# A change to a kernel

A Trainium2 kernel in raw Bass. Each change is traced through the code before it is run; then its result is given, and at the end why.

## The inputs

From the reference program:

~~~python
D_MODEL = 1024
BATCH = 1
SEQ = 1024
DEPTH = 1
DEC_BATCH = 8
DEC_SEQ = 8
PAST_LEN = 1024
PAGE_SIZE = 128
HEAD_DIM = 64
HEADS_PER_GROUP = 4
GROUPS = ((128, 1), (512, 4), (2048, 16))
N_GROUPS = 3
N_ATT_HEADS = N_GROUPS * HEADS_PER_GROUP
ATT_W = N_ATT_HEADS * HEAD_DIM
ATT_OUT_W = HEADS_PER_GROUP * HEAD_DIM
CONV_W = D_MODEL // 2
CONV_K = 3
D_FF = 4 * D_MODEL
N_BUCKETS = 32
MAX_DISTANCE = 2048
BLOCK = 128
EPS = 1e-6
SCALE = HEAD_DIM ** -0.5
SPLITS = (ATT_W, ATT_W, ATT_W, CONV_W, CONV_W, CONV_W, D_MODEL, D_MODEL)
PROJ_W = 3 * ATT_W + 3 * CONV_W + 2 * D_MODEL
kernel_name = "hybrid_dilated_attn_gated_conv_step"
_drawn_inputs = setup_inputs
def setup_inputs(seed: int = 0) -> dict:
    key = jax.random.key(seed)
    ks = jax.random.split(key, 20)
    f32 = jnp.float32
    n = lambda k, shape, s: jax.random.normal(k, shape, f32) * s
    wb = [min(win, PAST_LEN) for win, _ in GROUPS]
    return {
        "x_prompt": n(ks[0], (BATCH, SEQ, D_MODEL), 1.0),
        "x_sample": n(ks[1], (DEC_BATCH, DEC_SEQ, D_MODEL), 1.0),
        "cache_kv_g0": n(ks[2], (DEPTH, DEC_BATCH, wb[0], 2, HEADS_PER_GROUP, HEAD_DIM), 1.0),
        "cache_kv_g1": n(ks[3], (DEPTH, DEC_BATCH, wb[1], 2, HEADS_PER_GROUP, HEAD_DIM), 1.0),
        "cache_kv_g2": n(ks[4], (DEPTH, DEC_BATCH, wb[2], 2, HEADS_PER_GROUP, HEAD_DIM), 1.0),
        "state_conv": n(ks[5], (DEPTH, DEC_BATCH, CONV_K - 1, CONV_W), 1.0),
        "w_in": n(ks[6], (DEPTH, D_MODEL, PROJ_W), D_MODEL ** -0.5),
        "w_att_out": n(ks[7], (DEPTH, ATT_OUT_W, D_MODEL), ATT_OUT_W ** -0.5),
        "w_conv_out": n(ks[8], (DEPTH, CONV_W, D_MODEL), CONV_W ** -0.5),
        "w_o": n(ks[9], (DEPTH, D_MODEL, D_MODEL), D_MODEL ** -0.5),
        "conv_w": n(ks[10], (DEPTH, CONV_K, CONV_W), CONV_K ** -0.5),
        "conv_b": n(ks[11], (DEPTH, CONV_W), 0.02),
        "rel_bias": n(ks[12], (N_BUCKETS, N_ATT_HEADS), 0.5),
        "norm_mix": 1.0 + n(ks[13], (DEPTH, D_MODEL), 0.05),
        "norm_mlp": 1.0 + n(ks[14], (DEPTH, D_MODEL), 0.05),
        "w_ff1": n(ks[15], (DEPTH, D_MODEL, D_FF), D_MODEL ** -0.5),
        "w_ff2": n(ks[16], (DEPTH, D_FF, D_MODEL), D_FF ** -0.5),
        "norm_final": 1.0 + n(ks[17], (D_MODEL,), 0.05),
    }
def setup_inputs(seed=0):
    import zlib
    import numpy as np
    out = dict(_drawn_inputs(seed))
    spreads = {}
    factors = {'conv_b': 5.296}
    for name, (base, spread) in spreads.items():
        noise = np.random.default_rng([zlib.crc32(name.encode()), seed]).standard_normal(out[name].shape)
        drawn = base * np.exp(spread * noise) if base else spread * noise
        out[name] = __import__('jax').numpy.asarray(drawn.astype(out[name].dtype))
    for name, factor in factors.items():
        out[name] = (out[name] * factor).astype(out[name].dtype)
    return out
~~~

## The kernel

This version passes the check below. Parts that the changes do not touch are left out, as marked.

~~~python
from contextlib import ExitStack
import numpy as np
import concourse.bass as bass
from concourse import mybir
F32 = mybir.dt.float32
F32R = mybir.dt.float32r
ACT = mybir.ActivationFunctionType
ALU = mybir.AluOpType
AX_X = mybir.AxisListType.X
ds = bass.ds
P = 128
D = 1024
KD = D // P
# ... lines 14 to 16 left out
TOK = SEQ + SAMP
# ... lines 18 to 22 left out
CONV_W = 512
FC = CONV_W // P
# ... lines 25 to 30 left out
CH = ((0, 352), (352, 368), (720, 368))
# ... lines 32 to 34 left out
CH_LAST = ((0, 384), (384, 384), (768, 320))
FIRST, FIRST_TILES = 768, 6
# ... lines 37 to 39 left out
S_QKV, S_PROMPT, S_SAMPLE, S_GATE, S_OUT, S_MLP = 0, 18, 30, 46, 62, 70
NG_F, KF = 8, 4
HALF, HT = TOK // 2, TOK // 4
# ... lines 43 to 50 left out
FIRST_ORDER = [(0, 0), (1, 0), (0, 1), (1, 1)] + [(j, c) for j in range(2, KD) for c in range(2)]
FIRST_POS = {jc: n + 1 for n, jc in enumerate(FIRST_ORDER)}
# ... lines 53 to 76 left out
def key_products(g, half):
# ... lines 78 to 81 left out
        out.append((lo - 1, lo, 1))
    for n in range(lo, hi):
        wide = n + 1 < hi and prev[n + 1]
        out.append((n, n, 2 if wide else 1))
    return out
Y_BANKS = [(3, 4), (5, 7), (3, 4), (5, 7), (3, 4), (5, 7), (3, 4), (5, 7), (1, 2)]
Y_TURNED = list(range(1, 13)) + [13, 16, 14, 17, 15, 18]
class Step:
    def __init__(self, c, *terms):
        self.c, self.terms, self.p = c, terms, c % 2
        self.s, self.before = c, c // 2
        for factor, reg in terms:
            self.s = reg * factor + self.s
            self.before = reg * (factor // 2) + self.before
    def __add__(self, n):
        return Step(self.c + n, *self.terms)
def flat(ap):
    return ap.rearrange("p o t -> p (o t)")
def above_zero(value):
    return not isinstance(value, int) or value > 0
def wait_apart(eng, tab_in, *waits):
    values = [v if isinstance(v, int) else eng.compute_val(v) for _, v in waits]
# ... lines 104 to 107 left out
def build(nc, x_p, x_s, ckv, state, w_in, w_att, w_conv, w_o, conv_w, conv_b, rel_bias, g_mix,
# ... lines 109 to 112 left out
    RA, RB, RC, RW, RD = 0, 69632, 139264, 174080, 198656
    xhi = at("xhi", [P, KD, TOK], RA, F32R)
    xlo = at("xlo", [P, KD, TOK], RA + 34816, F32R)
    mhi = at("mhi", [P, KD, TOK], RA, F32R)
# ... lines 117 to 141 left out
    bhi = at("bhi", [P, FC, TOK], RC, F32R)
    blo = at("blo", [P, FC, TOK], RC + 17408, F32R)
# ... lines 144 to 162 left out
    ones = at("ones", [P, P], RD + 7776)
    ssqa = at("ssqa", [P, TOK], RD + 8288)
# ... lines 165 to 197 left out
    sga = at("sga", [P, KD, TOK], RB + 17408)
    ml = [at(f"ml{p}", [P, TOK], off) for p, off in enumerate((RB, RD + 3008))]
    yT = at("yT", [P, KD, TOK], RB + 17408)
    sqf = [at(f"sqf{p}", [P, TOK], RA + 32768 + 4352 * p) for p in range(2)]
    ssf = at("ssf", [P, TOK], RA + 41472)
# ... lines 203 to 205 left out
    banks8 = es.enter_context(nc.psum_tensor("bank", [P, 8, 512], F32))
    bank = [banks8[:, i, :] for i in range(8)]
# ... lines 208 to 221 left out
    w_hi, w_lo, ready = sem("weights_hi"), sem("weights_lo"), sem("chunk_ready")
    taken = [sem(f"chunk{c}_taken") for c in range(3)]
    id_in, tab_in, gb_in, x_in = sem("identity_in"), sem("tables_in"), sem("g_mix_in"), [sem(f"x_in{t}") for t in range(TILES)]
    root_warm, set_p, gb_pe, gb_c = sem("root_table_loaded"), sem("constants_set"), sem("g_mix_spread"), sem("g_mix_copied")
# ... lines 226 to 241 left out
    q_zero, k_in, q_in, v_in = sem("q_zeroed"), sem("sample_keys_in"), sem("sample_queries_in"), sem("sample_values_in")
# ... lines 243 to 250 left out
    res_pe, res_d = sem("residual_turned"), sem("residual_copied")
    m_d, m_hi, m_lo = sem("mixed"), sem("m_hi"), sem("m_lo")
    sq_a, sqa_p, h_hi, h_lo = sem("x2_squares"), sem("squares_added"), sem("h_hi"), sem("h_lo")
    n2_pe, r2_d = sem("norm2_sum"), sem("norm2")
# ... lines 255 to 258 left out
    u_hi, u_lo, u_done, s_sum = sem("unit_hi"), sem("unit_lo"), sem("unit_multiplied"), sem("weight_sums")
    p1_a, ev = sem("first_product_copied"), sem("products_added")
    f_a, f_hi, f_lo = sem("relu_squared"), sem("f_hi"), sem("f_lo")
    y_pe, y_t, y_d = sem("mlp_chunk"), sem("mlp_chunk_taken"), sem("mlp_added")
    xr_ld, xr_st = [sem(f"tile_loaded{i}") for i in range(4)], [sem(f"tile_stored{i}") for i in range(2)]
    gf_in, yT_d, sqf_a, ssf_p = sem("g_final_in"), sem("y_weighted"), sem("y_squares"), sem("y_squares_added")
    yn_pe, yn_d, yr_a = sem("y_norms"), sem("y_rstd"), sem("y_root")
# ... lines 266 to 282 left out
    def two(b0):
        return banks8[:, b0:b0 + 2, 0:HT]
# ... lines 285 to 294 left out
        t0, n = CH[c]
# ... lines 296 to 308 left out
    def out_copy(g, half):
        dil = GROUPS[g][1]
        src = bank[5][:, :]
# ... lines 312 to 433 left out
        def sequence_loads(b, last=False):
# ... lines 435 to 565 left out
    def _(pe):
        def chunk(st_, nk, c, hi, lo, tile_wait=None, k0=0, k1=None):
            if k0 == 0:
                if c == 0:
                    pe.wait_ge(w_lo, st_.s + 1)
                if above_zero(st_.s):
                    pe.wait_ge(taken[c], st_.s)
            t0, n = CH[c]
            for k in range(k0, k1 or nk):
                if tile_wait:
                    tile_wait(k)
                a, b = hi[:, k, t0:t0 + n], lo[:, k, t0:t0 + n]
                pe.matmul(bank[c][:, 0:n], wh[st_.p][:, k, :], a, start=(k == 0), stop=False)
                pe.matmul(bank[c][:, 0:n], wh[st_.p][:, k, :], b, start=False, stop=False)
                last = pe.matmul(bank[c][:, 0:n], wl[st_.p][:, k, :], a, start=False, stop=(k == nk - 1))
            if k1 in (None, nk):
                last.then_inc(ready, 1)
# ... lines 583 to 617 left out
        def turn(kv, k, grp):
            if grp == 0:
                pe.wait_ge(stg_a, kv + 7)
                for c in range(3):
                    pe.wait_ge(taken[c], kv + 7)
                pe.wait_ge(bt_a, 3)
                pe.wait_ge(const_d, 2)
            wait_apart(pe, tab_in, (tm_a if grp == 1 else tm_d, kv if grp == 1 else kv * 2))
            for i in range(4 * grp, min(4 * grp + 4, TILES)):
                w = rows_of(i)
                last = pe.transpose(bank[3 + grp][0:w, (i % 4) * P:(i % 4) * P + P], stg[k % 2][:, i * P:i * P + w], ident[:])
            last.then_inc(tm_pe, 1)
# ... lines 630 to 634 left out
        pe.wait_ge(set_p, 1)
# ... lines 636 to 646 left out
        chunk(Step(1), KD, 1, xhi, xlo)
        pe.wait_ge(x_lo, 18)
        chunk(Step(0), KD, 2, xhi, xlo)
        chunk(Step(1), KD, 2, xhi, xlo)
        for c in range(3):
            chunk(Step(2), KD, c, xhi, xlo)
            tables(c)
        chunk(Step(3), KD, 0, xhi, xlo)
        tables(None)
        for c in (1, 2):
            chunk(Step(3), KD, c, xhi, xlo)
# ... lines 658 to 671 stand in the diff
            pe.wait_ge(s_d, i * 16 + (32 * g + 4 * j))
            for n in (2 * j, 2 * j + 1):
# ... lines 674 to 696 left out
        def values(g, i, half):
# ... lines 698 to 702 left out
            for n, (key, q0, nq) in enumerate(key_products(g, half)):
# ... lines 704 to 711 left out
            pe.transpose(bank[6][0:32, 0:P], st[:].rearrange("p h k -> p (h k)"), ident[:]).then_inc(pt_pe, 1)
        def pair(g, i, first=False):
# ... lines 714 to 719 stand in the diff
                chunk(st0, KD, 1, xhi, xlo)
                scores(g, i, 1)
                chunk(st0, KD, 2, xhi, xlo)
            else:
                scores(g, i, 0)
                chunk(st0, KD, 0, xhi, xlo)
                scores(g, i, 1)
                chunk(st0, KD, 1, xhi, xlo)
            scores(g, i, 2)
            turn_probs(g, i, 0)
            if first:
# ... lines 731 to 744 left out
        pair(0, 0, first=True)
# ... lines 746 to 758 left out
        def turn_keys(b, j):
            if j == 0:
                pe.wait_ge(k_in, b * 64 + 64)
            pe.wait_ge(kt_a if j % 2 == 0 else kt_d, b * 3 + j // 2)
            for n, (hp, tile) in enumerate(KEYS[j]):
                last = pe.transpose(bank[6 + j % 2][:, n * P:(n + 1) * P], kvc[:, tile, hp * P:(hp + 1) * P], ident[:])
            last.then_inc(kt_pe, 1)
# ... lines 766 to 809 left out
                last = pe.matmul(bank[4][:, 32 * hp:32 * hp + 32], osn[:, hp * P:(hp + 1) * P], fold[:], start=True, stop=True)
            last.then_inc(so_pe, 1)
# ... lines 812 to 821 stand in the diff
                chunk(st0, FC, 0, bhi, blo)
                turn_sample_out(b - 1)
                turn_keys(b, 2)
                turn_keys(b, 3)
                chunk(st0, FC, 1, bhi, blo)
                turn_keys(b, 4)
                chunk(st0, FC, 2, bhi, blo)
            sample_scores(b)
            chunk(st0 + 1, KD, 0, xhi, xlo, k1=4)
            turn_maxima(b)
            chunk(st0 + 1, KD, 0, xhi, xlo, k0=4)
            chunk(st0 + 1, KD, 1, xhi, xlo)
# ... lines 834 to 840 stand in the diff
        pe.wait_ge(pt_d, 24)
        pe.wait_ge(o_a, 6)
        sample(0)
        with pe.Fori(1, NB_S) as b:
            sample(b)
        def gate(i, p):
            st_ = Step(S_GATE + 2 * p, (4, i))
            chunk(st_, KD, 0, xhi, xlo)
            if isinstance(i, int) and p == 0:
# ... lines 850 to 853 left out
            pe.wait_ge(res_d, i * 6 + 3 * p)
# ... lines 855 to 874 left out
        with pe.Fori(1, 4) as i:
            for p in range(2):
                for c in range(3):
                    chunk(Step(S_OUT + p, (2, i)), KD, c, mhi, mlo)
# ... lines 879 to 884 left out
        def unit(g, l, operand, b0, fresh=True):
            pe.wait_ge(u_lo, unit_at(g, l) + 1)
            for c in range(2):
# ... lines 888 to 896 stand in the diff
                                             fresh and k == 0, k == KF - 1)
            last.then_inc(u_done, 1)
        def up_pair(g, q):
            n, l0 = pair_at(g, q), 7 * q
            first = isinstance(g, int) and g == 0
            bA, bB, bC, bD = (4, 6, 0, 2) if first else (0, 2, 4, 6)
            if first:
                pe.wait_ge(f_a, 1)
            else:
                pe.wait_ge(f_a, n * 8 + 5)
                if q == 0:
                    pe.wait_ge(y_t, (g - 1) * 24 + DOWN_POS[(6, 2)])
# ... lines 909 to 912 left out
            elif q == 0:
                pe.wait_ge(y_t, g * 24)
# ... lines 915 to 920 left out
            if first:
# ... lines 922 to 928 left out
            unit(g, l0 + 5, hall[:, B21], bA, fresh=False)
            pe.wait_ge(ev, n * 5 + 3)
            unit(g, l0 + 6, hall[:, B22], bD, fresh=False)
        def down(g):
            first = isinstance(g, int) and g == 0
            used = ((4, 5, 6), (7, 2, 3)) if first else ((0, 1, 2), (3, 4, 5))
            for j, c in DOWN_ORDER:
                l = 14 + j
# ... lines 937 to 949 stand in the diff
                    last = pe.matmul(out, ul[p][:, k, :], a, start=False, stop=(k == KF - 1))
# ... lines 951 to 962 stand in the diff
        plain_unit(5, (B11, B12), 0, True)
        plain_unit(6, (B21, B22), 0, False)
        up_pair(0, 1)
        down(0)
        with pe.Fori(1, NG_F - 1) as g:
            up_pair(g, 0)
            up_pair(g, 1)
# ... lines 970 to 978 stand in the diff
                last = pe.matmul(out[:, 0:n], ll[:, j, k, :], a, start=False, stop=(k == KF - 1))
            return last
        def turn_y(t, ks):
            w = rows_of(t)
            for k in ks:
                last = pe.transpose(bank[Y_BANKS[t][k // 4]][0:w, k % 4 * P:k % 4 * P + P], yT[:, k, t * P:t * P + w], ident[:])
                if k in (3, KD - 1):
                    last.then_inc(yt_pe, 1)
        def sums(tiles, out, of, start, stop):
            for t in tiles:
                last = pe.matmul(out[0:rows_of(t), t:t + 1], of[:, t * P:t * P + rows_of(t)], one[:],
                                 start=(start and t == tiles[0]), stop=stop, skip_group_check=True)
            return last
# ... lines 992 to 1003 stand in the diff
                pe.wait_ge(yT_d, 2 * KD)
                if t >= 2:
                    pe.wait_ge(yt_a, t - 1)
                    pe.wait_ge(yt_d, t - 1)
                turn_y(t, range(KD))
# ... lines 1009 to 1021 stand in the diff
            if t < 8:
# ... lines 1023 to 1025 left out
        pe.wait_ge(sqf_a, 2 * KD)
        sums(range(FIRST_TILES, TILES), bank[0], sqf[1], False, True).then_inc(yn_pe, 1)
        pe.wait_ge(y_t, 184 + KD)
        pe.wait_ge(yT_d, 3 * KD)
        for t in range(FIRST_TILES, TILES):
            turn_y(t, range(4, KD))
    @block.scalar
    def _(act):
        def split_hi(st_, nk):
            act.wait_ge(w_raw[st_.p], st_.before * 16 + 16)
            if above_zero(st_.s * 3 - 3):
                act.wait_ge(ready, st_.s * 3 - 3)
            act.activation(wh[st_.p][:, 0:nk, :], wr[st_.p][:, 0:nk, :], ACT.Copy).then_inc(w_hi, 1)
        def chunk_in(st_, c):
            act.wait_ge(ready, st_.s * 3 + (c + 1))
        act.wait_ge(set_p, 3)
# ... lines 1042 to 1052 left out
        def split_x_hi(t):
            w = rows_of(t)
            for half in range(2):
                n = 2 * t + half
                act.wait_ge(x_pe, n + 1)
                act.activation(xhi[:, 4 * half:4 * half + 4, t * P:t * P + w],
                               bank[3 + n % 4][:].rearrange("p (k t) -> p k t", k=4)[:, :, 0:w], ACT.Copy).then_inc(x_hi, 1)
        def stage_first(s, c, count):
            act.wait_ge(ready, count)
            if c == 0:
                act.activation(*stage_chunk(s, 0, 0), ACT.Copy).then_inc(taken[0], 1)
                return
            act.activation(*stage_chunk(s, 0, 2), ACT.Copy).then_inc(stg_a, 1)
            act.activation(stg[s][:, SEQ:TOK], bank[2][:, SEQ - CH[2][0]:CH[2][1]], ACT.Copy).then_inc(taken[2], 1)
# ... lines 1067 to 1188 left out
        for g in range(NG):
# ... lines 1190 to 1194 left out
            with act.Fori(0, 2) as i:
                st0, st1 = (Step(S_PROMPT + 4 * g + p, (2, i)) for p in range(2))
# ... lines 1197 to 1228 left out
        def keys_act(b, j):
# ... lines 1230 to 1233 left out
            else:
                act.activation(kTs[:, :, 0:P], bank[6][:, 0:256].rearrange("p (k c) -> p k c", k=2), ACT.Copy).then_inc(kt_a, 1)
# ... lines 1236 to 1239 left out
        def combined_hi(n):
            act.wait_ge(cf_st, 48)
            act.wait_ge(cm_d, n * 3 + 3)
            act.activation(athi[:, :, ds(n * P, P)], cS[:], ACT.Copy).then_inc(at_hi, 1)
        def sample_out(b):
            act.wait_ge(so_pe, b + 1)
            for h in range(NH):
                half, hp = 64 * (h % 2), h // 2
                act.activation(ats[half:half + 64, hp, ds(b * T_S, T_S)],
                               bank[4][half:half + 64, 32 * hp + 8 * h:32 * hp + 8 * h + 8], ACT.Copy).then_inc(ats_a, 1)
        def sample(b):
            st0 = Step(S_SAMPLE, (2, b))
# ... lines 1252 to 1256 left out
            act.activation(bb[:, 0:352], bank[0][:, 0:352], ACT.Copy).then_inc(taken[0], 1)
# ... lines 1258 to 1262 left out
            act.activation(bb[:, 720:TOK], bank[2][:, 0:368], ACT.Copy).then_inc(taken[2], 1)
# ... lines 1264 to 1271 left out
            for c, (t0, n) in enumerate(CH):
                chunk_in(st0 + 1, c)
                act.activation(sg[:, t0:t0 + n], bank[c][:, 0:n], ACT.Sigmoid).then_inc(taken[c], 1)
# ... lines 1275 to 1278 left out
            act.wait_ge(mb_d, b * 3 + 3)
            act.dma_start(d_m[ds(b, 1)].rearrange("o p t -> (o p) t"), bb[:]).then_inc(m_st, 16)
# ... lines 1281 to 1286 stand in the diff
            if isinstance(i, int) and p == 0:
                sample_out(NB_S - 1)
                combined_hi(NB_S - 1)
                act.wait_ge(ats_a, 32)
                act.activation(athi[:, :, SEQ:TOK], ats[:], ACT.Copy).then_inc(at_hi, 1)
            if p == 1:
                act.wait_ge(m_st, 16 * NB_S)
# ... lines 1294 to 1311 stand in the diff
                act.wait_ge(ready, 3 * (S_MLP - 4 + l))
            elif l >= 16:
                act.wait_ge(y_pe, g * 24 + DOWN_POS[(l - 16, 2)])
            elif l < 2:
                act.wait_ge(y_pe, (g - 1) * 24 + DOWN_POS[(6 + l, 2)])
            else:
                act.wait_ge(u_done, up_at(g, l - 2) + 1)
            act.activation(uh[(l - 3) % 2][:], src[:], ACT.Copy).then_inc(u_hi, 1)
        def up_hi(g, q, i):
            n = pair_at(g, q)
            loaded = g * 64 + 16 * (q + 1)
            src, *wait = ((uraw[A11], r_in[A11], loaded), (s2, s_sum, n * 4 + 2), (uraw[A21], s_sum, n * 4 + 3),
                          (s1, s_sum, n * 4 + 1), (uraw[A22], r_in[A22], loaded), (uraw[A12], r_in[A12], loaded),
                          (uraw[A12], s_sum, n * 4 + 4))[i]
            unit_hi(g, 7 * q + i, src, *wait)
# ... lines 1327 to 1329 left out
        def chain(e, parity, tile, half, src=None):
            r = rel[parity]
            if src is not None:
                if above_zero(e - 1):
                    act.wait_ge(f_lo, e - 1)
                act.activation(split2(r[:]), src, ACT.Relu).then_inc(f_a, 1)
            else:
                act.activation(r[:], r[:], ACT.Relu).then_inc(f_a, 1)
            act.wait_ge(f_a, e * 2 + 1)
            act.activation(r[:], r[:], ACT.Square).then_inc(f_a, 1)
            act.wait_ge(f_a, e * 2 + 2)
            act.activation(chain_out(fhi, tile, half), r[:], ACT.Copy).then_inc(f_hi, 1)
        def chain_12(g, q):
            n = pair_at(g, q)
            act.wait_ge(ev, n * 5 + 5)
            chain(n * 4 + 7, 1, 2 * q, 1)
        def up_act(g, q):
            n, l0 = pair_at(g, q), 7 * q
# ... lines 1348 to 1354 stand in the diff
                act.wait_ge(h_lo, 2 * KD)
            else:
                act.wait_ge(ev, n * 5)
            act.wait_ge(u_done, up_at(g, l0) + 1)
            act.activation(split2(u2[:]), two(bA), ACT.Copy).then_inc(p1_a, 1)
# ... lines 1360 to 1363 left out
            chain(n * 4 + 4, 0, 2 * q + 1, 1)
# ... lines 1365 to 1373 left out
            act.wait_ge(u_done, up_at(g, l0 + 5) + 1)
# ... lines 1375 to 1381 left out
        def last_hi(j):
            slot = DOWN_SLOT[j % 4]
            act.wait_ge(r_in[slot], (NG_F - 1) * 64 + 16 * (j // 4 + 3))
            act.wait_ge(u_done, up_at(NG_F - 1, 11) + 1)
            act.activation(lh[:, j], uraw[slot][:], ACT.Copy).then_inc(u_hi, 1)
        for j in range(KD):
# ... lines 1388 to 1392 left out
            for c in range(3):
                act.wait_ge(taken[c], st_.s + 1)
            act.activation(h_blocks(j % 2, 0, j // 2), halves(x2[:, j, :]), ACT.Copy, scale=g2c[:, j:j + 1]).then_inc(h_hi, 1)
            wait_apart(act, tab_in, (sqa_p, j))
            act.activation(sq2[:], x2[:, j, :], ACT.Square).then_inc(sq_a, 1)
            if j:
                act.wait_ge(x2_st[(j - 1) % 2], 16 * ((j - 1) // 2 + 1))
                act.wait_ge(h_lo, j)
                act.activation(x2[:, j - 1, :], x2[:, j - 1, :], ACT.Copy, scale=g2c[:, j - 1:j]).then_inc(h_scaled, 1)
        def t_parts(n):
            k = T_ORDER[n]
            act.wait_ge(t_d, 4 * k + 4)
            for m in range(2):
                act.activation(tall[:, 2 * m:2 * m + 2, 0, k, :], halves(x2[:, 2 * k + m, :]), ACT.Copy).then_inc(h_hi, 1)
# ... lines 1407 to 1411 left out
        act.activation(x2[:, KD - 1, :], x2[:, KD - 1, :], ACT.Copy, scale=g2c[:, KD - 1:KD]).then_inc(h_scaled, 1)
# ... lines 1413 to 1415 left out
        act.wait_ge(u_done, 2)
        act.wait_ge(r2_d, 3)
        act.wait_ge(h_lo, KD + 2)
        chain(0, 0, 0, 0, two(4))
# ... lines 1420 to 1428 stand in the diff
            up_act(g, 0)
            up_act(g, 1)
            down_act(g)
        up_act(NG_F - 1, 0)
        up_act(NG_F - 1, 1)
# ... lines 1434 to 1442 stand in the diff
            act.wait_ge(yt_pe, Y_TURNED[2 * t])
            if t >= 3:
                act.wait_ge(y_st[t % 3], 16 * (t // 3))
            act.activation(yt[t % 3][0:w, 0:512], bank[banks[0]][0:w, :], ACT.Copy,
# ... lines 1447 to 1449 left out
        chain_12(NG_F - 1, 1)
# ... lines 1451 to 1454 left out
        for j in range(KD):
            if j == 2:
                act.wait_ge(yn_d, 1)
                act.activation(rst[:, 1, 0:FIRST_TILES], rst[:, 0, 0:FIRST_TILES], ACT.Sqrt).then_inc(yr_a, 1)
# ... lines 1459 to 1465 left out
        act.activation(rst[:, 1, FIRST_TILES:TILES], rst[:, 0, FIRST_TILES:TILES], ACT.Sqrt).then_inc(yr_a, 1)
# ... lines 1467 to 1470 left out
    def _(dve):
        f32 = lambda ap: ap.bitcast(F32)
        def split_lo(st_, nk):
            dve.wait_ge(w_hi, st_.s + 1)
            dve.tensor_tensor(wl[st_.p][:, 0:nk, :], wr[st_.p][:, 0:nk, :], f32(wh[st_.p][:, 0:nk, :]),
                              ALU.subtract).then_inc(w_lo, 1)
        def chunk_in(st_, c):
            dve.wait_ge(ready, st_.s * 3 + (c + 1))
        def rstd(sem_d, base, sem_a, roots, sl):
# ... lines 1480 to 1487 left out
            dve.scalar_tensor_tensor(r, y, 1.5, r, ALU.add, ALU.mult).then_inc(sem_d, 1)
# ... lines 1489 to 1620 left out
        for g in range(NG):
# ... lines 1622 to 1630 left out
            with dve.Fori(0, 2) as i:
                st0, st1 = (Step(S_PROMPT + 4 * g + p, (2, i)) for p in range(2))
# ... lines 1633 to 1705 left out
        def sample(b):
            st0 = Step(S_SAMPLE, (2, b))
# ... lines 1708 to 1740 left out
            dve.tensor_reduce(sr[:, 4, 0:32], over(sr[:, 3, :]), AX_X, ALU.add).then_inc(al_d, 1)
# ... lines 1742 to 1761 left out
        def gate_dve(i, p):
            j = i * 2 + p
            st_ = Step(S_GATE + 2 * p, (4, i))
            split_lo(st_ + 1, 2)
            if isinstance(i, int) and i + p == 0:
# ... lines 1767 to 1769 left out
                dve.tensor_tensor(atlo[:, :, SEQ:TOK], ats[:], f32(athi[:, :, SEQ:TOK]), ALU.subtract).then_inc(at_lo, 1)
            for k in range(3):
# ... lines 1772 to 1781 stand in the diff
                dve.tensor_tensor(g, bank[c][:, 0:n], g, ALU.mult).then_inc(taken[c], 1)
        def add_convolution(i, p):
            st_, j = Step(S_GATE + 2 * p + 1, (4, i)), i * 2 + p
            for c in range(3):
                dve.wait_ge(taken[c], st_.s + 1)
            dve.wait_ge(mix_in[p], i * 16 + 16)
            g = col(sga, j, KD, 0, TOK)
            dve.tensor_tensor(g, g, ml[p][:], ALU.add).then_inc(m_d, 1)
        def m_split_lo(j):
            dve.wait_ge(m_hi, j + 1)
            dve.tensor_tensor(mlo[:, j, :], sga[:, j, :], f32(mhi[:, j, :]), ALU.subtract).then_inc(m_lo, 1)
        for p in range(2):
            gate_dve(0, p)
            mixed(0, p)
            add_convolution(0, p)
        with dve.Fori(1, 3) as i:
            for p in range(2):
                gate_dve(i, p)
                mixed(i, p)
                add_convolution(i, p)
        gate_dve(3, 0)
# ... lines 1803 to 1810 stand in the diff
        for j in range(5, KD):
            m_split_lo(j)
        def unit_lo(g, l, src):
            p = (l - 3) % 2
            dve.wait_ge(u_hi, unit_at(g, l) + 1)
            dve.tensor_tensor(ul[p][:], src[:], f32(uh[p][:]), ALU.subtract).then_inc(u_lo, 1)
# ... lines 1817 to 1820 left out
        def last_lo(j):
            dve.wait_ge(u_hi, unit_at(NG_F - 1, 14 + j) + 1)
            dve.tensor_tensor(ll[:, j], uraw[DOWN_SLOT[j % 4]][:], f32(lh[:, j]), ALU.subtract).then_inc(u_lo, 1)
        def sum_1(g, q):
# ... lines 1825 to 1829 left out
            dve.tensor_tensor(s1[:], uraw[A21][:], uraw[A22][:], ALU.add).then_inc(s_sum, 1)
# ... lines 1831 to 1841 left out
        def chain_lo(e, parity, tile, half):
            dve.wait_ge(f_hi, e + 1)
            dve.tensor_tensor(chain_out(flo, tile, half), rel[parity][:], f32(chain_out(fhi, tile, half)),
                              ALU.subtract).then_inc(f_lo, 1)
        def add_products(g, l, b0, src, out):
            dve.wait_ge(u_done, up_at(g, l) + 1)
            dve.tensor_tensor(split2(out[:]), two(b0), split2(src[:]), ALU.add).then_inc(ev, 1)
        def add_12(g, q):
            n = pair_at(g, q)
            dve.wait_ge(f_lo, n * 4 + 6)
            add_products(g, 7 * q + 6, 2 if isinstance(g, int) and g == 0 else 6, u2, rel[1])
        def inverse_squares(c):
            t0, n = CH[c]
            dve.wait_ge(r2_d, c + 1)
            dve.reciprocal(r2b[:, t0:t0 + n], r2b[:, t0:t0 + n]).then_inc(r2_d, 1)
        def up_dve(g, q):
            n, l0 = pair_at(g, q), 7 * q
            first = isinstance(g, int) and g == 0
            bB, bC, bD = (6, 0, 2) if first else (2, 4, 6)
# ... lines 1861 to 1867 stand in the diff
                inverse_squares(0)
            dve.wait_ge(p1_a, n + 1)
            add_products(g, l0 + 1, bB, u2, u2)
            up_lo(g, q, 3)
            dve.wait_ge(ev, n * 5 + 1)
            add_products(g, l0 + 2, bC, u2, u3)
            up_lo(g, q, 4)
            dve.wait_ge(ev, n * 5 + 2)
            dve.wait_ge(f_lo, n * 4 + 3)
            add_products(g, l0 + 3, bD, u3, rel[0])
            up_lo(g, q, 5)
            sum_4(g, q)
            chain_lo(n * 4 + 4, 0, 2 * q + 1, 1)
            dve.wait_ge(f_lo, n * 4 + 4)
# ... lines 1882 to 1885 left out
            chain_lo(n * 4 + 5, 1, 2 * q + 1, 0)
# ... lines 1887 to 1889 left out
            elif isinstance(g, int) and g == NG_F - 1:
                last_lo(0)
            else:
                down_lo(g, 0)
            chain_lo(n * 4 + 6, 0, 2 * q, 0)
        def mlp_add(g, j, c):
            first = isinstance(g, int) and g == 0
            used = ((4, 5, 6), (7, 2, 3)) if first else ((0, 1, 2), (3, 4, 5))
            pos = DOWN_POS[(j, c)]
            t0, n = CH[c]
            if c == 0:
                dve.wait_ge(xr_ld[j % 4], g * 32 + 16 * (j // 4 + 1))
            dve.wait_ge(y_pe, g * 24 + pos)
            if above_zero(g * 24 + (pos - 1)):
                dve.wait_ge(y_d, g * 24 + (pos - 1))
            dve.tensor_tensor(acc[:, 0:n], bank[used[j % 2][c]][:, 0:n], r2b[:, t0:t0 + n], ALU.mult).then_inc(y_t, 1)
            dve.wait_ge(y_t, g * 24 + pos)
            x = xring[:, j % 4, t0:t0 + n]
            dve.tensor_tensor(x, acc[:, 0:n], x, ALU.add).then_inc(y_d, 1)
        def down_dve(g):
            add_12(g, 1)
            down_lo(g, 1)
            chain_lo(pair_at(g, 1) * 4 + 7, 1, 2, 1)
            for j, c in DOWN_ORDER:
                if isinstance(g, int) and g == 0 and j == 0:
                    if c:
                        inverse_squares(c)
                    dve.wait_ge(r2_d, c + 4)
                mlp_add(g, j, c)
                if c == 2 and j < 6:
                    down_lo(g, j + 2)
                if c == 2 and j == 6:
                    up_lo(g + 1, 0, 0)
                    sum_1(g + 1, 0)
                    sums_23(g + 1, 0)
        def token_sums(k):
            b1, b2 = x2[:, 2 * k, :], x2[:, 2 * k + 1, :]
            first, second = slice(0, HALF), slice(HALF, TOK)
            dve.wait_ge(h_scaled, 2 * k + 2)
            dve.tensor_tensor(b1[:, first], b1[:, second], b1[:, first], ALU.subtract).then_inc(t_d, 1)
# ... lines 1930 to 1932 left out
            dve.tensor_tensor(b2[:, second], b2[:, second], b1[:, first], ALU.subtract).then_inc(t_d, 1)
            dve.wait_ge(t_d, 4 * k + 3)
            dve.tensor_tensor(b2[:, first], b2[:, first], b2[:, second], ALU.subtract).then_inc(t_d, 1)
        dve.wait_ge(res_d, 24)
        for j in range(KD):
# ... lines 1938 to 1942 left out
            for c, (t0, n) in enumerate(CH):
                chunk_in(st_, c)
                x = x2[:, j, t0:t0 + n]
                dve.tensor_tensor(x, bank[c][:, 0:n], x, ALU.add).then_inc(taken[c], 1)
# ... lines 1947 to 1957 left out
        def mean_squares():
            for c, (t0, n) in enumerate(CH):
                dve.wait_ge(n2_pe, c + 1)
                dve.tensor_scalar(r2b[:, t0:t0 + n], bank[c][:, 0:n], 1.0 / D, EPS, ALU.mult, ALU.add).then_inc(r2_d, 1)
# ... lines 1962 to 1970 left out
        chain_lo(0, 0, 0, 0)
        chain_lo(1, 1, 0, 1)
        t_lo_parts(3)
# ... lines 1974 to 1981 stand in the diff
        with dve.Fori(1, NG_F - 1) as g:
            up_dve(g, 0)
            up_dve(g, 1)
            down_dve(g)
        up_dve(NG_F - 1, 0)
        up_dve(NG_F - 1, 1)
        dve.wait_ge(gf_in, 16)
        def add(j, src, out, e):
            t0, n = src
            dve.wait_ge(y_d, e)
            done = dve.tensor_tensor(acc[:, 0:n], out[:, 0:n], r2b[:, t0:t0 + n], ALU.mult)
            return done
        def add_rest(j, t0, n, e, taken_sem, count, between=None):
            dve.wait_ge(taken_sem, count)
            x = x_last(j)[:, t0:t0 + n]
            dve.tensor_tensor(x, acc[:, 0:n], x, ALU.add).then_inc(y_d, 1)
# ... lines 1998 to 2008 left out
        add_12(NG_F - 1, 1)
        last_lo(1)
        chain_lo(8 * NG_F - 1, 1, 2, 1)
        for j, c in FIRST_ORDER:
            dve.wait_ge(xr_ld[j % 4], (NG_F - 1) * 32 + 16 * (j // 4 + 1))
            t0, n = CH_LAST[c]
            e = 167 + FIRST_POS[(j, c)]
            dve.wait_ge(y_pe, e + 1)
            add(j, CH_LAST[c], bank[2 * (j % 2) + c], e).then_inc(y_t, 1)
            add_rest(j, t0, n, e, y_t, e + 1, j + 2 if c and j + 2 < KD else None)
        for j in range(KD):
            t0, n = CH_LAST[2]
            if j == KD - 1:
                y_out(5)
            if j == 2:
                dve.wait_ge(yn_pe, 1)
                dve.tensor_scalar(rst[:, 0, 0:FIRST_TILES], bank[6][:, 0:FIRST_TILES], 1.0 / D, EPS, ALU.mult,
                                  ALU.add).then_inc(yn_d, 1)
                rstd(yn_d, 1, yr_a, 1, (slice(None), slice(0, FIRST_TILES)))
            dve.wait_ge(y_pe, 184 + j + 1)
            add(j, CH_LAST[2], bank[1 + j % 2], 184 + j).then_inc(y_t, 1)
            add_rest(j, t0, n, 184 + j, y_t, 184 + j + 1)
            if 2 <= j < KD - 1:
                y_out(j - 2)
        dve.wait_ge(yn_pe, 2)
        dve.tensor_scalar(rst[:, 0, FIRST_TILES:8], bank[0][:, FIRST_TILES:8], 1.0 / D, EPS, ALU.mult, ALU.add).then_inc(yn_d, 1)
        dve.tensor_scalar(rst[0:SAMP, 0, 8:9], bank[0][0:SAMP, 8:9], 1.0 / D, EPS, ALU.mult, ALU.add).then_inc(yn_d, 1)
        dve.wait_ge(yn_d, 7)
        rstd(yn_d, 7, yr_a, 2, (slice(None), slice(FIRST_TILES, TILES)))
        for t in range(FIRST_TILES, TILES):
            y_out(t)
    @block.gpsimd
    def _(pool):
        pool.memset(sr[:, 0, :], 1.0).then_inc(set_p, 1)
        pool.wait_ge(set_p, 1)
        pool.memset(relb[N_BUCKETS:N_BUCKETS + 1, :], 1.0).then_inc(set_p, 1)
        pool.wait_ge(set_p, 2)
        pool.memset(ssq[:], 1.0).then_inc(set_p, 1)
        pool.wait_ge(set_p, 3)
        pool.memset(toe2[:], NEG / SCALE).then_inc(set_p, 1)
        pool.wait_ge(set_p, 4)
        pool.memset(bias_s[:], NEG / SCALE).then_inc(set_p, 1)
# ... lines 2051 to 2057 left out
        pool.wait_ge(set_p, 4)
# ... lines 2059 to 2064 left out
        pool.wait_ge(set_p, 5)
# ... lines 2066 to 2084 left out
        pool.wait_ge(set_p, 5)
        pool.memset(qbd[:], 0.0).then_inc(q_zero, 1)
        pool.memset(vx[:], 0.0).then_inc(q_zero, 1)
        pool.memset(xs[:, 296:3 * P], 0.0).then_inc(q_zero, 1)
        pool.wait_ge(q_zero, 3)
        pool.wait_ge(at_lo, 9)
        pool.memset(ones[:], 1.0).then_inc(set_p, 1)
        pool.wait_ge(set_p, 6)
        pool.memset(ssqa[:], 0.0).then_inc(set_p, 1)
        pool.wait_ge(set_p, 7)
        for j in range(KD):
            pool.wait_ge(sq_a, j + 1)
            pool.dma_start(d_x2[j], x2[:, j, :]).then_inc(x2_st[j % 2], 16)
            pool.tensor_tensor(ssqa[:], ssqa[:], sq2[:], ALU.add).then_inc(sqa_p, 1)
# ... lines 2099 to 2105 stand in the diff
            pool.wait_ge(ssf_p, j)
        for j in range(1, KD - 1):
# ... lines 2108 to 2114 stand in the diff
_OUTS = [(1, SEQ, D), (NB_S, T_S, D), (1, 1, 128, 2, 4, 64), (1, 1, 512, 2, 4, 64), (1, 1, 1024, 2, 4, 64),
         (1, 1, 2, CONV_W), (1, NB_S, T_S, 2, 4, 64), (1, NB_S, T_S, 2, 4, 64), (1, NB_S, T_S, 2, 4, 64),
# ... lines 2117 to 2137 left out
~~~

## The check

Each version is built for the chip and then run in the instruction-level simulator with its race detector on. The run must end, and the outputs must be finite and agree with the reference within bounds. A version can fail by a data race, a semaphore race, a deadlock, NaN or inf, wrong values, a read of memory that it has not written, or a refusal by the build. The simulator fills memory that was never written with NaN and refuses most reads of bytes that still belong to an earlier tile. The race detector takes semaphore waits and drains, with what follows from them, as order. Queue order serves between TensorE's matmuls and transposes, except in the row-tile case below; on another engine it does not order a compute instruction's write after an earlier compute instruction's read, whatever the distance. It also counts as data races, when nothing orders them, two engines on one PSUM bank and 32-partition quadrant, reads included; two matmuls from different row tiles of one tiling mode into one bank and quadrant; and two Pool instructions in which different Q7 cores both read or both write the same 16 partitions, the cores being counted from each operand's start partition. A wait on an engine's compute instruction covers its earlier compute instructions. Most reads of SBUF or PSUM bytes last written under another tensor's name are refused, padding included.

## Change 1, to the kernel above

~~~diff
--- before.py
+++ after.py
@@ -658,14 +658,11 @@
         for s in range(4, 6):
             for c in range(3):
                 chunk(Step(s), KD, c, xhi, xlo)
-        with pe.Fori(0, 2) as i:
-            for k in range(6):
-                for c in range(3):
-                    chunk(Step(6 + k, (6, i)), KD, c, xhi, xlo)
-                    if k:
-                        turn(i * 6 + (k - 1), k - 1, c)
+        for kv in range(12):
             for c in range(3):
-                turn(i * 6 + 5, 5, c)
+                chunk(Step(6 + kv), KD, c, xhi, xlo)
+                if kv:
+                    turn(kv - 1, (kv - 1) % 6, c)
         def scores(g, i, j):
             if j == 0:
                 pe.wait_ge(u_in, i * 48 + 48 * (2 * g + 1))
@@ -714,6 +711,8 @@
             st0, st1 = (Step(S_PROMPT + 4 * g + p, (2, i)) for p in range(2))
             if first:
                 chunk(st0, KD, 0, xhi, xlo)
+                for c in range(3):
+                    turn(11, 5, c)
                 pe.wait_ge(tm_d, 24)
                 pe.wait_ge(tm_a, 12)
                 scores(g, i, 0)
@@ -812,10 +811,15 @@
         def sample(b):
             st0 = Step(S_SAMPLE, (2, b))
             if isinstance(b, int):
-                for c in range(3):
-                    chunk(st0, FC, c, bhi, blo)
-                for j in range(5):
-                    turn_keys(b, j)
+                chunk(st0, FC, 0, bhi, blo)
+                chunk(st0, FC, 1, bhi, blo)
+                turn_keys(b, 0)
+                turn_keys(b, 1)
+                chunk(st0, FC, 2, bhi, blo)
+                turn_keys(b, 2)
+                turn_keys(b, 3)
+                pe.wait_ge(q_zero, 3)
+                turn_keys(b, 4)
             else:
                 turn_keys(b, 0)
                 turn_keys(b, 1)
@@ -834,7 +838,6 @@
             turn_sample_probs(b)
             chunk(st0 + 1, KD, 2, xhi, xlo)
             sample_values(b)
-        pe.wait_ge(q_zero, 3)
         pe.wait_ge(fold_in, 64)
         pe.wait_ge(b_lo, 12)
         pe.wait_ge(pt_a, 30)
@@ -888,9 +891,18 @@
                 for k in range(KF):
                     last = unit_products(g, l, operand, k, c, banks8[:, b0 + c, 0:HT], fresh and k == 0, k == KF - 1)
             last.then_inc(u_done, 1)
+        def norm_sums():
+            pe.wait_ge(sqa_p, 8)
+            pe.wait_ge(set_p, 6)
+            pe.wait_ge(res_d, 24)
+            for c, (t0, n) in enumerate(CH):
+                pe.wait_ge(taken[c], S_MLP)
+                pe.matmul(bank[c][:, 0:n], ones[:], ssqa[:, t0:t0 + n], start=True, stop=True).then_inc(n2_pe, 1)
         def plain_unit(l, operands, b0, fresh):
             pe.wait_ge(u_lo, unit_at(0, l) + 1)
             for h in range(2):
+                if l == 4 and h == 1:
+                    norm_sums()
                 for c in range(2):
                     for k in range(KF):
                         last = unit_products(0, l, hall[:, operands[h]], k, c, banks8[:, b0 + 2 * h + c, 0:HT],
@@ -937,13 +949,15 @@
                 p = (l - 3) % 2
                 if c == 0:
                     pe.wait_ge(u_lo, unit_at(g, l) + 1)
-                if j == 0 and c < 2:
-                    pe.wait_ge(f_lo, g * 8 + (7 + c))
                 if j >= 2:
                     pe.wait_ge(y_t, g * 24 + DOWN_POS[(j - 2, c)])
                 t0, w = CH[c]
                 out = bank[used[j % 2][c]][:, 0:w]
                 for k in range(KF):
+                    if j == 0 and k == 0 and c == 0:
+                        pe.wait_ge(f_lo, g * 8 + 4)
+                    if j == 0 and k == KF // 2 and c < 2:
+                        pe.wait_ge(f_lo, g * 8 + (7 + c))
                     a, b = fhi[:, k, t0:t0 + w], flo[:, k, t0:t0 + w]
                     pe.matmul(out, uh[p][:, k, :], a, start=(k == 0), stop=False)
                     pe.matmul(out, uh[p][:, k, :], b, start=False, stop=False)
@@ -951,12 +965,6 @@
                 last.then_inc(y_pe, 1)
         pe.wait_ge(h_lo, 7)
         plain_unit(3, (B11, B12), 4, True)
-        pe.wait_ge(sqa_p, 8)
-        pe.wait_ge(set_p, 6)
-        pe.wait_ge(res_d, 24)
-        for c, (t0, n) in enumerate(CH):
-            pe.wait_ge(taken[c], S_MLP)
-            pe.matmul(bank[c][:, 0:n], ones[:], ssqa[:, t0:t0 + n], start=True, stop=True).then_inc(n2_pe, 1)
         pe.wait_ge(h_lo, 8)
         plain_unit(4, (B21, B22), 4, False)
         pe.wait_ge(r2_d, 3)
@@ -970,9 +978,11 @@
             down(g)
         up_pair(NG_F - 1, 0)
         up_pair(NG_F - 1, 1)
-        def products(j, src, out, ks=range(KF)):
+        def products(j, src, out, ks=range(KF), split=None):
             t0, n = src
             for k in ks:
+                if split and k == KF // 2:
+                    pe.wait_ge(f_lo, split)
                 a, b = fhi[:, k, t0:t0 + n], flo[:, k, t0:t0 + n]
                 pe.matmul(out[:, 0:n], lh[:, j, k, :], a, start=(k == 0), stop=False)
                 pe.matmul(out[:, 0:n], lh[:, j, k, :], b, start=False, stop=False)
@@ -992,12 +1002,12 @@
         for j, c in FIRST_ORDER:
             if c == 0:
                 pe.wait_ge(u_lo, unit_at(NG_F - 1, 14 + j) + 1)
-            if j == 0:
-                pe.wait_ge(f_lo, 8 * NG_F - 1 + c)
+            if j + c == 0:
+                pe.wait_ge(f_lo, 8 * NG_F - 4)
             if j >= 2:
                 pe.wait_ge(y_t, 168 + FIRST_POS[(j - 2, c)])
-            products(j, CH_LAST[c], bank[2 * (j % 2) + c]).then_inc(y_pe, 1)
-        turned = {1: 0, 2: 1, 4: 2, 5: 3, 6: 4, 7: 5}
+            products(j, CH_LAST[c], bank[2 * (j % 2) + c], range(KF), 8 * NG_F - 1 + c if j == 0 else None).then_inc(y_pe, 1)
+        turned = {2: 0, 3: 1, 4: 2, 5: 3, 6: 4, 7: 5}
         for j in range(KD):
             if j in turned:
                 t = turned[j]
@@ -1009,13 +1019,15 @@
             pe.wait_ge(y_t, 184 + j - 1 if j >= 2 else 168 + FIRST_POS[(6 + j, 1 - j)])
             products(j, CH_LAST[2], bank[1 + j % 2], range(2))
             if j == KD - 1:
-                pe.wait_ge(ssf_p, 2 * KD - 3)
+                pe.wait_ge(ssf_p, 2 * KD - 4)
                 sums(range(FIRST_TILES, TILES), bank[0], ssf, True, False)
             products(j, CH_LAST[2], bank[1 + j % 2], range(2, KF)).then_inc(y_pe, 1)
             if j == 1:
                 pe.wait_ge(set_p, 8)
-                pe.wait_ge(ssf_p, KD - 1)
-                sums(range(FIRST_TILES), bank[6], ssf, True, True).then_inc(yn_pe, 1)
+                pe.wait_ge(ssf_p, KD - 2)
+                sums(range(FIRST_TILES), bank[6], ssf, True, False)
+                pe.wait_ge(sqf_a, KD)
+                sums(range(FIRST_TILES), bank[6], sqf[1], False, True).then_inc(yn_pe, 1)
         pe.wait_ge(yT_d, 3 * KD - 1)
         pe.wait_ge(y_t, 184 + KD - 1)
         for t in range(FIRST_TILES, TILES):
@@ -1281,6 +1293,10 @@
         sample(0)
         with act.Fori(1, NB_S) as b:
             sample(b)
+        def m_hi_part(j):
+            act.wait_ge(ready, 3 * (S_OUT - 1))
+            act.wait_ge(m_d, j + 1)
+            act.activation(mhi[:, j, :], sga[:, j, :], ACT.Copy).then_inc(m_hi, 1)
         def gate_act(i, p):
             j, st_ = i * 2 + p, Step(S_GATE + 2 * p, (4, i))
             split_hi(st_ + 1, 2)
@@ -1294,18 +1310,22 @@
                 act.wait_ge(at_lo, 9)
             for c, (t0, n) in enumerate(CH):
                 chunk_in(st_, c)
-                if c == 2:
+                last = isinstance(i, int) and i + p == 4
+                if c == 2 and not last:
                     split_hi(st_ + 2, KD)
                 act.activation(col(sga, j, KD, t0, t0 + n), bank[c][:, 0:n], ACT.Sigmoid).then_inc(taken[c], 1)
+                if c == 2 and last:
+                    m_hi_part(0)
+                    split_hi(st_ + 2, KD)
         for p in range(2):
             gate_act(0, p)
-        with act.Fori(1, 4) as i:
+        with act.Fori(1, 3) as i:
             for p in range(2):
                 gate_act(i, p)
-        act.wait_ge(ready, 3 * (S_OUT - 1))
-        for j in range(KD):
-            act.wait_ge(m_d, j + 1)
-            act.activation(mhi[:, j, :], sga[:, j, :], ACT.Copy).then_inc(m_hi, 1)
+        for p in range(2):
+            gate_act(3, p)
+        for j in range(1, KD):
+            m_hi_part(j)
         def unit_hi(g, l, src, *wait):
             act.wait_ge(*wait)
             if isinstance(g, int) and g == 0 and l < 5:
@@ -1348,7 +1368,11 @@
             first = isinstance(g, int) and g == 0
             bA = 4 if first else 0
             up_hi(g, q, 1)
-            if q == 1 and not first:
+            if first:
+                act.wait_ge(u_done, 4)
+                chain(2, 0, 1, 0, two(0))
+                chain(3, 1, 1, 1, two(2))
+            elif q == 1:
                 chain_12(g, 0)
             up_hi(g, q, 2)
             if first:
@@ -1420,9 +1444,6 @@
         chain(1, 1, 0, 1, two(6))
         t_parts(3)
         up_hi(0, 1, 0)
-        act.wait_ge(u_done, 4)
-        chain(2, 0, 1, 0, two(0))
-        chain(3, 1, 1, 1, two(2))
         up_act(0, 1)
         down_act(0)
         with act.Fori(1, NG_F - 1) as g:
@@ -1434,9 +1455,12 @@
         def squares(j, first):
             cols = slice(0, FIRST) if first else slice(FIRST, TOK)
             act.wait_ge(y_d, 168 + FIRST_POS[(j, 1)] if first else 184 + j + 1)
-            done = (0 if first else KD - 1) + j - 1
-            if j >= 2:
-                act.wait_ge(ssf_p, done)
+            if first and j >= 2:
+                act.wait_ge(ssf_p, j - 1)
+            elif not first and j >= 2:
+                act.wait_ge(ssf_p, KD - 3 + j)
+            elif not first and j == 1:
+                act.wait_ge(yn_pe, 1)
             act.activation(sqf[j % 2][:, cols], x_last(j)[:, cols], ACT.Square).then_inc(sqf_a, 1)
         def y_out(t):
             w, banks = rows_of(t), Y_BANKS[t]
@@ -1772,10 +1796,12 @@
                 dve.wait_ge(res_pe, j * 3 + (k + 1))
                 n = 512 if k < 2 else SAMP
                 dve.tensor_copy(col(x2, j, KD, 512 * k, 512 * k + n), bank[3 + k][:, 0:n]).then_inc(res_d, 1)
-            split_lo(st_ + 2, KD)
-        def mixed(i, p):
+            if not (isinstance(i, int) and i + p == 4):
+                split_lo(st_ + 2, KD)
+        def mixed(i, p, cs=range(3)):
             st_, j = Step(S_GATE + 2 * p + 1, (4, i)), i * 2 + p
-            for c, (t0, n) in enumerate(CH):
+            for c in cs:
+                t0, n = CH[c]
                 chunk_in(st_, c)
                 dve.wait_ge(taken[c], st_.s)
                 g = col(sga, j, KD, t0, t0 + n)
@@ -1803,8 +1829,10 @@
         mixed(3, 0)
         add_convolution(3, 0)
         gate_dve(3, 1)
+        mixed(3, 1, (0,))
         m_split_lo(0)
-        mixed(3, 1)
+        split_lo(Step(S_OUT), KD)
+        mixed(3, 1, (1, 2))
         for j in range(1, 5):
             m_split_lo(j)
         add_convolution(3, 1)
@@ -1861,7 +1889,10 @@
             if q == 1 and not first:
                 add_12(g, 0)
             up_lo(g, q, 1)
-            if q == 1 and not first:
+            if first:
+                chain_lo(2, 0, 1, 0)
+                chain_lo(3, 1, 1, 1)
+            elif q == 1:
                 chain_lo(n * 4 + 3, 1, 0, 1)
             up_lo(g, q, 2)
             if first:
@@ -1974,8 +2005,6 @@
         up_lo(0, 1, 0)
         sum_1(0, 1)
         sums_23(0, 1)
-        chain_lo(2, 0, 1, 0)
-        chain_lo(3, 1, 1, 1)
         dve.wait_ge(h_lo, 2 * KD)
         up_dve(0, 1)
         down_dve(0)
@@ -2099,7 +2128,7 @@
             pool.wait_ge(sqa_p, j + 1)
         pool.memset(one[:], 1.0).then_inc(set_p, 1)
         pool.wait_ge(set_p, 8)
-        for j in range(1, KD):
+        for j in range(1, KD - 1):
             pool.wait_ge(sqf_a, j + 1)
             pool.tensor_tensor(ssf[:, 0:FIRST], sqf[0][:, 0:FIRST] if j == 1 else ssf[:, 0:FIRST], sqf[j % 2][:, 0:FIRST],
                                ALU.add).then_inc(ssf_p, 1)
@@ -2108,7 +2137,7 @@
             pool.wait_ge(sqf_a, KD + j + 1)
             pool.tensor_tensor(ssf[:, FIRST:TOK], sqf[0][:, FIRST:TOK] if j == 1 else ssf[:, FIRST:TOK], sqf[j % 2][:, FIRST:TOK],
                                ALU.add).then_inc(ssf_p, 1)
-            pool.wait_ge(ssf_p, KD - 1 + j)
+            pool.wait_ge(ssf_p, KD - 2 + j)
     es.close()
 _INS = ["x_prompt", "x_sample", "cache_kv_g0", "cache_kv_g1", "cache_kv_g2", "state_conv", "w_in", "w_att_out",
         "w_conv_out", "w_o", "conv_w", "conv_b", "rel_bias", "norm_mix", "norm_mlp", "w_ff1", "w_ff2", "norm_final"]
~~~

### Trace

1. Hunks in diff order.
- PE key turning: the twelve key/value steps (6 to 17) unrolled; `turn(kv-1)` follows each chunk, and `turn(11)` moves into the first pair. Banks 0-5, `stg`, `tm_pe`.
- PE `sample(0)`: key turns interleaved with chunks; the `q_zero` wait moves. Banks 0-2, 6, 7.
- `norm_sums`: moved from between units 3 and 4 to the middle of unit 4. Banks 0-2, `n2_pe`.
- `down`: the `f_lo` wait is split, 8g+4 first and 8g+7+c at k=2.
- `products`/`FIRST_ORDER`: the same split for the last group.
- `turned`, `ssf_p` counts, `sums` into bank 6, and `squares`: the final squares addition.
- ACT/DVE: `m_hi_part(0)` earlier, `gate_act(3, p)` unrolled, `split_lo(S_OUT)` later.
- ACT/DVE: chains 2 and 3 move inside `up_act`/`up_dve`.
- Pool: first squares loop is one shorter.

2. Key turning. For kv=1, `turn(0, 0, 0)` waits `taken[c]` ≥ 7, step 6 consumed. For kv=6, `turn(5, 5, 0)` now follows chunk c=0 of step 12 and reads `stg[1]`; kv=5 was staged with odd parity. `turn(11, 5, c)` comes after `chunk(st0, ..., 0)` of step 18 and waits `taken` ≥ 18; that chunk waits the same value on bank 0. Turns write banks 3-5, chunks write 0-2. Does chunk 12 or 18 need a weight split that ACT or DVE issues only after copying turn 5 or 11? Those copy lines are left out; nothing printed forms a cycle.

3. `sample(0)`. `turn_keys(0, 0)` and `(0, 1)` need `kt_a`, `kt_d` ≥ 0. Chunk 2 follows, before any turn that needs `kt_a` ≥ 1. So all three chunks precede the first turn that depends on ACT or DVE, and no printed wait cycles. `q_zero` is still waited before turn 4 and before the scores. Turns 0-3 read `kvc`, not a printed memset destination. No fault in the printed lines.

4. `norm_sums`. `plain_unit(4, ..., 4, False)` uses banks 4, 5 at h=0 and 6, 7 at h=1; the sums use 0, 1, 2, so the open accumulation groups are in other banks. Units 5 and 6 on banks 0-3 still follow `r2_d` 3. The position of unit 4's `unit_lo` against `mean_squares` is left out.

5. Moved chains. `up_hi(0, 1, 1)` is l=8 and waits `u_done` for unit 6, count 4, so it does not depend on chain 2. Chain 2 then reads banks 0, 1 and chain 3 reads 2, 3. DVE issues `up_lo` 1, then `chain_lo(2)`, `chain_lo(3)`, in ACT's order. Unit 7 needs `f_a` ≥ 1, from chain 0. No cycle among these.

6. `m_hi_part(0)` overwrites `xhi` through `mhi`. It runs at step 60, c=2, with `ready` ≥ 183, so matmuls of steps 0-60 are complete; the old wait had this value. `m_d` ≥ 1 came from j=0. DVE's `split_lo(Step(S_OUT))` follows `m_split_lo(0)`, which waits `m_hi` 1; ACT does that before `split_hi` of step 62. Step 61, c=0 uses weights split earlier. Closed.

7. Squares. Pool's first loop makes 6 increments and the second 6, total 12 = 2·KD-4. For second-round j, `KD - 3 + j` equals 6+(j-1), addition j-1 done. `sums(..., True, False)` starts only at t=0, clearing bank 6's bits; the other columns overwrite, and the second pass over `sqf[1]` adds. It waits `sqf_a` ≥ 8, the eighth square. Closed.

8. The `down` data. Which chains does `f_lo` ≥ 8g+4 cover? `chain_12(g, 0)` is e=4·pair_at(g,0)+7, and `down_dve` ends pair q=1 with 4·pair_at(g,1)+7. The old thresholds 8g+7 and 8g+8 fit pair_at=2g+q-1. Pair q=0 writes tiles 1, 1, 0, 0 as e=8g to 8g+3, and pair q=1 writes tiles 3, 3, 2, 2 as e=8g+4 to 8g+7. In group 0, chains 0-3 write tiles 0 and 1. So k=0, 1 are complete at 8g+4. At k=2, c=0 needs the first half of tile 2 (e=8g+6) and gets 8g+7; c=1 gets 8g+8. Operand reads are right.

9. The old wait also protected the output bank. What does `down` overwrite at k=0? `used[0][0]` is bank 0 (bank 4 for g=0). In `up_pair(g, 1)`, `bA` is 0 (4 for g=0), and `unit(g, l0 + 5, hall[:, B21], bA, fresh=False)` completes a product in `two(bA)`. Who reads it? The next pair takes bank A only after `f_a` ≥ n*8+5. Each chain gives two `f_a` increments, the first from the Relu; 8n+5 = 2(4n+2)+1 is the Relu of chain 4n+2, the previous pair's number +6. So ACT's Relu of chain 8g+6 reads `two(bA)` after `act.wait_ge(u_done, up_at(g, l0 + 5) + 1)`.

10. Does a remaining wait order that Relu before `down`'s first matmul? For g=1: formerly `f_lo` ≥ 15 required `chain_lo(14)`, hence Relu 14. Now `f_lo` ≥ 12 stops at e=11. The preceding `ev` ≥ n*5+3 covers DVE's sums, banks B to D, but not that Relu. `u_lo` for l=14 remains: on DVE `down_lo(g, 0)` stands before `chain_lo(n * 4 + 6, ...)`, so it does not imply that chain's completion. It needs ACT's `u_hi` for l=14.

11. Could ACT issue that `u_hi` after Relu 14, closing the race indirectly? The lines around it are left out. Printed DVE order puts the l=14 split before chain +6, and ACT's explicit wait on unit l0+5 is separate from the wait `unit_hi` already makes. That favours the split before the Relu, but does not prove it. With the split first, PE can receive `u_lo` 14 and begin `start=True` on bank 0 with Relu 14 unordered. The k=2 wait comes after two k-steps have written the bank.

12. The last group repeats this: (0, 0) writes bank 0 after `f_lo` ≥ 60, while chain 62's Relu reads banks 0, 1. `last_hi(0)` itself waits only for unit 11, so it need not follow unit 12, let alone the Relu. c=1's bank 1 is protected by the earlier k=2 wait of 63. The Trainium skill's PSUM page says a TensorE write and a ScalarE read on one bank and quadrant raise a collision, with guarding due by bank.

13. Weighing. Most moves close. The remaining exposure is bank A, whose old protection was the removed high `f_lo` wait: the new threshold covers the fhi/flo reads but not the destination. It is met first in `down(0)` on bank 4 against chain 6's Relu, unless left-out ACT order covers it. The forecast is a PSUM data race, with some doubt resting on that order.

Verdict before the run: it fails with a data race (chance of passing: 30 in 100).

### Result

The version read memory that it had not written, or went out of bounds.

~~~text
RuntimeError: Attempt to read data for sbuf tensor sga_145 (id: 102) accessed memory that's potentially conflicting with
  - ats_138 (line 112, 
~~~

## Trying a fix

The cut message says that a read of `sga_145` met bytes potentially in conflict with `ats_138`; line 112 belongs to `ats_138`. No step found this. `gate_act` guards its sample epilogue with `isinstance(i, int) and p == 0`. While ACT ran i=1 to 3 in a `Fori`, only `gate_act(0, 0)` matched. The change's `for p in range(2): gate_act(3, p)` makes i the integer 3, so `gate_act(3, 0)` traces `sample_out(NB_S - 1)` again. Its old `so_pe` wait is already met, and it writes `ats` over `sga`, which already holds gate columns. It also repeats `combined_hi` and the `athi` copy. The repair must confine the epilogue to the first gate, as `gate_dve` does with `i + p == 0`. Narrowing the guard keeps the unrolled last gates, which `m_hi_part(0)` needs.

~~~diff
--- before.py
+++ after.py
@@ -1301,5 +1301,5 @@
             j, st_ = i * 2 + p, Step(S_GATE + 2 * p, (4, i))
             split_hi(st_ + 1, 2)
-            if isinstance(i, int) and p == 0:
+            if isinstance(i, int) and i + p == 0:
                 sample_out(NB_S - 1)
                 combined_hi(NB_S - 1)
~~~

With `i + p == 0` the epilogue is traced once, before the first gate writes, so `ats` no longer overwrites `sga`, and `ats_a` and `at_hi` get their former counts. The patch adds no wait and no tile. The remaining risk is the exposure of steps 9 to 12, which this failure may have hidden: `down` may start its first bank before the Relu of chain 8g+6 has read it. Left-out ACT order decides that, so a pass is uncertain. Chance of passing: 50 in 100.

The patched version failed with a data race.

~~~text
PsumBankConflict: PSUM bank conflict (core 0): PE WRITE(bank) and the earlier Activation READ(bank) both use PSUM bank 4, partitions 0-31, and nothing orders them: the earlier instruction is Activation instruction #641 and engine PE is only synchronized with Activation instructions through #640. Two engines may not access one 2048-byte PSUM bank within the same 32-partition quadrant at the same time, reads included and whether or not their bytes overlap (here partitions 0-127 on Activation and 0-127 on PE): the bank is one single-ported RAM per partition and the hardware does not arbitrate. On trn2 the NEFF runs to completion and NRT reports TRAINIUM_NC_ERROR_TYPE_PSUM_COLLISION (NRT_EXEC_COMPLETED_WITH_ERR, code 1004), a colliding read can return corrupted data and a colliding Activation or DVE write is mostly dropped; measured for every pairing of a PE write, an Activation read or write and a DVE read or write in one block, clean across quadrants and across banks. Order the two with a semaphore wait, or put them on different banks. (neuron-cc's scheduler fences such pairs, in a pas
~~~

### A second try, on top of the first

The run shows that the first fault is gone and another that it hid now shows; the first patch was right. The message, cut at its end, names a PE write and Activation read #641 on bank 4, with PE synchronized only through #640. This is steps 9 to 12. In group 0, `bA` is bank 4; chain 6's Relu reads `two(bA)`, and `down(0)` starts there after `f_lo` 4, which stops at chain 3. #641 is likely that Relu and #640 the l=14 `u_hi`. Chain e's Relu makes `f_a` 2e+1; for e=8g+6 that is 16g+13. The last group has the same slip on bank 0: e=62, count 125, or `16 * NG_F - 3`. Waiting for the Relu alone guards both banks and keeps the split `f_lo` waits.

~~~diff
--- before.py
+++ after.py
@@ -957,4 +957,5 @@
                     if j == 0 and k == 0 and c == 0:
                         pe.wait_ge(f_lo, g * 8 + 4)
+                        pe.wait_ge(f_a, g * 16 + 13)
                     if j == 0 and k == KF // 2 and c < 2:
                         pe.wait_ge(f_lo, g * 8 + (7 + c))
@@ -1005,4 +1006,5 @@
             if j + c == 0:
                 pe.wait_ge(f_lo, 8 * NG_F - 4)
+                pe.wait_ge(f_a, 16 * NG_F - 3)
             if j >= 2:
                 pe.wait_ge(y_t, 168 + FIRST_POS[(j - 2, c)])
~~~

The new waits order both `two(bA)` reads before the first matmul on bank 4 or 0; queue order on PE covers bank 5 or 1. The old `f_lo` threshold 8g+7 already required the same Relu at this point, so no new deadlock arises. The other banks follow the printed `ev` and `f_lo` waits. What remains is the reworked final squares and turns, which rest partly on left-out lines; a pass is likelier than not. Chance of passing: 77 in 100.

The patched version passed the check.

The patched version passed; it was not run on a chip. The new `f_a` waits cure the bank fault and give up part of the wider split's overlap: two k-steps now wait for the Relu. The message named bank 4, so the last group's wait is not proven alone. That queue order covers bank 5 or 1 in `down` guesses at `DOWN_ORDER`, which is left out. That the other banks follow the printed `ev` and `f_lo` waits also rests on left-out lines of `up_pair` and `up_dve`.

## Why change 1 failed

The check refuses most reads of bytes last written under another tensor's name.

The second rule is the check's as well: two engines on one PSUM bank and quadrant need an order between them. The higher `f_lo` threshold used to supply it.

A chip would likely be harmed by the repeated epilogue (not run). The repeated waits are on counts already met, and `bank[4]` has meanwhile been reused for residual transposes (`bank[3 + k]`), so wrong values go into bytes shared with `sga` and into the sample columns of `athi`.

The trace in hindsight. Step 6 went wrong. It treated the unrolling of `gate_act(3, p)` only through `m_hi_part(0)` and the weight splits, never ran the body with i=3, p=0, and called the move closed.

Steps 8 to 11 hold. They separated the operand reads from the output bank, and the second run bore out the exposure on bank 4, with PE synchronized one Activation instruction short. Step 13 named the right race, but the run met the refused read first. The last group of step 12 was mended together with `down`, so no run shows that half alone. Step 12's statement that `last_hi(0)` waits only for unit 11 is inexact; it also waits on `r_in`.

To carry over. When iterations are peeled from a runtime loop into calls with integer indices, evaluate every `isinstance(i, int)` guard in the called body for each peeled value, and check whether the buffers it writes have since been reused under another name. When a wait is lowered, ask what it protected besides the operands: the output bank may still have a reader.
